# A change to a kernel

A Trainium2 kernel in raw Bass. Each change is traced through the code before it is run; then its result is given, and at the end why.

## The inputs

From the reference program:

~~~python
D_MODEL = 1024
BATCH = 1
SEQ = 256
DEPTH = 2
D_BRANCH = 512
M_HEADS = 4
M_HEAD_DIM = D_BRANCH // M_HEADS
M_CHUNK = 64
M_CONV = 4
R_BLOCKS = 8
R_BLOCK_DIM = D_BRANCH // R_BLOCKS
R_CONV = 4
R_C = 8.0
A_HEADS = 8
A_HEAD_DIM = D_BRANCH // A_HEADS
IDX_HEADS = 8
IDX_DIM = 64
TOPK_MAX = 256
Q_BLOCK = 128
ROPE_THETA = 10000.0
D_FF = 3 * D_MODEL
FFN_CONV = 3
EPS = 1e-6
IN_SPLITS = (
    2 * D_BRANCH,
    D_BRANCH,
    D_BRANCH,
    M_HEADS,
    M_HEADS,
    D_BRANCH,
    D_BRANCH,
    D_BRANCH,
    D_BRANCH,
    D_BRANCH,
    IDX_HEADS * IDX_DIM,
    IDX_DIM,
    IDX_HEADS,
    3 * D_MODEL,
)
N_IN = sum(IN_SPLITS)
DEPTH_2 = 1
D_MIX = 2 * D_MODEL
D_SSD = D_MIX // 2
D_SC = D_MIX - D_SSD
SSD_HEADDIM = 64
SSD_HEADS = D_SSD // SSD_HEADDIM
SSD_GROUPS = 4
SSD_HPG = SSD_HEADS // SSD_GROUPS
SSD_STATE = 128
SSD_CONV = 4
D_XBC = D_SSD + 2 * SSD_GROUPS * SSD_STATE
CHUNK = 128
SC_GROUPS = 16
SC_CONV = 3
N_META = 16
META_PAD = CHUNK - N_META
def setup_inputs(seed=0):
    out = dict(first_inputs(seed))
    for name, value in second_inputs(seed + 1).items():
        if name != "x":
            out[name + "_2"] = value
    return out
def setup_inputs(seed=0):
    import zlib
    import numpy as np
    out = dict(_drawn_inputs(seed))
    spreads = {}
    factors = {'mlstm_i_bias': 64.0,
     'rglru_b_a': 7.557,
     'rglru_b_x': 3.866,
     'ssd_norm_2': 10.044,
     'sc_norm_2': 11.072,
     'router_group_b_2': 24.818,
     'router_expert_b_2': 39.574,
     'norm_final_2': 8.067,
     'mlstm_conv_b': 2.917,
     'mlstm_norm': 2.784,
     'ssd_conv_b_2': 3.128,
     'norm_ffn_2': 7.451}
    for name, (base, spread) in spreads.items():
        noise = np.random.default_rng([zlib.crc32(name.encode()), seed]).standard_normal(out[name].shape)
        drawn = base * np.exp(spread * noise) if base else spread * noise
        out[name] = __import__('jax').numpy.asarray(drawn.astype(out[name].dtype))
    for name, factor in factors.items():
        out[name] = (out[name] * factor).astype(out[name].dtype)
    return out
~~~

## The kernel

This version passes the check below. Parts that the changes do not touch are left out, as marked.

~~~python
import math
from contextlib import ExitStack
import numpy as np
import concourse.bass as bass
from concourse import mybir
F32 = mybir.dt.float32
F32R = mybir.dt.float32r
I32 = mybir.dt.int32
ALU = mybir.AluOpType
ACT = mybir.ActivationFunctionType
AX_X = mybir.AxisListType.X
P = 128
T = 256
D = 1024
KT = D // P
DEPTH = 2
# ... lines 17 to 21 left out
HEADS_A = 8
# ... lines 23 to 27 left out
M_NORM, M_CW, M_CB, M_G, M_RW, M_RB, M_BA, M_BX, M_LAM, M_IB, M_FB, M_N = (
    0, 8, 40, 48, 52, 68, 72, 76, 80, 84, 85, 86)
F_CW, F_CB, F_NORM, F_N = 0, 72, 96, 104
# ... lines 31 to 61 left out
META = 16
TM = META + T
# ... lines 64 to 68 left out
IN_2 = len(SECTION_2)
# ... lines 70 to 72 left out
SLOTS = 5 * P
# ... lines 74 to 77 left out
MOE = [("G", 0, 0), ("G", 0, 1), ("U", 0, 0), ("U", 0, 1)]
# ... lines 79 to 86 left out
Q_NFIN, Q_NMIX, Q_CW, Q_CB, Q_D, Q_G, Q_SW, Q_SG, Q_NFF, Q_NOUT, Q_DT, Q_AL, Q_RB, Q_N = (
    0, 8, 16, 80, 96, 104, 112, 136, 144, 152, 160, 161, 162, 163)
SPAN = ((0, 0, T), (P - META, T, T - P + META), (2 * P - META, 2 * T - P + META, META))
# ... lines 90 to 97 stand in the diff
def mlstm_parts(c, parts):
    return [(part, (c - 20 - part) // 2) for part in sorted(parts, reverse=True)
# ... lines 100 to 107 left out
COUNT = dict(
# ... lines 109 to 112 left out
    squares=8, squares_added=2, sum_done=2, std_ready=2, scaled=16, act_hi=8, act_lo=8, x_ready=8,
# ... lines 114 to 123 left out
def program(nc, xT, positions, par_1, consts, w_in, w_a, w_x, w_branch, w_out, ffn_up, ffn_down,
            par_2, mask_2, metaT, w_in_2, w_out_2, w_group, w_expert, e_gate, e_up, e_down, out):
    ctx = ExitStack()
    with ctx:
        first, second, mid, moe = ExitStack(), ExitStack(), ExitStack(), ExitStack()
        def sb(name, shape, dt=F32, scope=ctx):
            return scope.enter_context(nc.sbuf_tensor(name, shape, dt))
        psum = [ctx.enter_context(nc.psum_tensor(f"bank{i}", [P, 512], F32)) for i in range(8)]
        main = psum[0:2]
        sem = {n: ctx.enter_context(nc.semaphore(n)) for n in COUNT}
# ... lines 134 to 147 left out
        ones = sb("ones", [P, T])
        eps = sb("eps", [P, 1])
# ... lines 150 to 164 left out
        hx = sb("hx", [P, KT, TM], scope=second)
        nf2 = sb("nf2", [P, KT * TM], scope=second)
        p2 = second.enter_context(nc.sbuf_tensor("p2", [P, Q_N], F32, side="right"))
        w_route = second.enter_context(nc.sbuf_tensor("w_route", [P, KT, 20], F32, side="right"))
        act2_h = sb("act2_h", [P, KT, TM], F32R, mid)
        act2_l = sb("act2_l", [P, KT, TM], F32R, mid)
        y2_h = sb("y2_h", [P, 2 * KT, T], F32R, mid)
        y2_l = sb("y2_l", [P, 2 * KT, T], F32R, mid)
# ... lines 173 to 182 left out
        spare_w = sb("spare_w", [P, 2048], scope=moe)
        xt_h = sb("xt_h", [P, KT, SLOTS], F32R, moe)
        xt_l = sb("xt_l", [P, KT, SLOTS], F32R, moe)
        ut_h = sb("ut_h", [P, 2, D], F32R, moe)
        ut_l = sb("ut_l", [P, 2, D], F32R, moe)
# ... lines 188 to 193 left out
        tri = sb("tri", [P, P], scope=moe)
        diag = sb("diag", [20, 20], scope=moe)
        first_of = sb("first_of", [P, PER_GROUP], scope=moe)
        norm2_m = sb("norm2_m", [P, 2, T], scope=moe)
        small_m = sb("small_m", [P, 256], scope=moe)
# ... lines 199 to 210 left out
        ident = cst[:, K_ID:K_ID + P]
# ... lines 212 to 248 left out
        def at2(col, *shape, of=None):
            n = int(np.prod(shape))
            ap = (work2 if of is None else of)[:, col:col + n]
            if len(shape) == 1:
                return ap
            names = "abcd"[:len(shape)]
            return ap.rearrange(f"p ({' '.join(names)}) -> p {' '.join(names)}",
                                **{a: s for a, s in zip(names[1:], shape[1:])})
        o = 0
        norm_f2 = at2(0, KT, TM, of=nf2)
# ... lines 259 to 286 left out
        fin_std, fin_r = norm2_m[:, 0, :], norm2_m[:, 1, :]
        rt = at2(0, 2, 20, of=small_m)
        route = [at2(40 + 8 * i, 2, 4, of=small_m) for i in range(8)]
        rcol = [at2(104 + 2 * i, 2, of=small_m) for i in range(12)]
# ... lines 291 to 296 stand in the diff
        raw_m = [w_raw[i][:] for i in order] + [x_t[:].rearrange("p k t -> p (k t)"), spare_w[:]]
        hi_m, lo_m = ([w[i][:] for i in order] + [x[:]] for w, x in ((w_hi, w_hi_m), (w_lo, w_lo_m)))
        def need(eng, name, L, k):
            v = L * COUNT[name] + k
            if not isinstance(v, int) or v > 0:
                eng.wait_ge(sem[name], v)
        class Own:
# ... lines 304 to 308 left out
            def settle(self):
                self.eng.wait_ge(self.sem, self.base + self.k)
# ... lines 311 to 353 left out
        def mixed_out(eng):
            need(eng, "group_done", DEPTH, 2 * MIX_2)
        block = ctx.enter_context(nc.Block())
        @block.sync
        def _(sp):
# ... lines 359 to 416 left out
            def load_moe(i, src):
                if i < RING:
                    lower_done(sp, DEPTH, MIX_2 - RING + i)
                elif i == RING:
# ... lines 421 to 427 stand in the diff
                    .then_inc(sem[moe_landed(i)], 16)
            def layer(L, next_source):
                load(L, 2, source(L, 2))
                sp.wait_ge(sem["zeros_ready"], 1)
# ... lines 432 to 436 left out
                if isinstance(L, int):
                    need(sp, "y_lo", L, 5)
                    for dst, src in ((p2[:], par_2), (mask2[:], mask_2),
                                     (meta[:], metaT.rearrange("(k p) t -> p k t", p=P)),
                                     (w_route[:, :, 0:4], w_group[0].rearrange("(k p) n -> p k n", p=P)),
                                     (w_route[:, :, 4:20], w_expert[0].rearrange("(k p) n -> p k n", p=P)),
                                     (dt_w[:], w_in_2[0][:, COL_2["dt"]:COL_2["dt"] + HEADS_S]
                                      .rearrange("(k p) n -> p k n", p=P))):
                        sp.dma_start(dst, src).then_inc(sem["par_2"], 16)
                with sp.Fori(0, N_FF - 1) as n:
                    load(L, MIX + 2, ffn_source(L, 0, n + 1), n)
                    load(L, MIX + 3, ffn_source(L, 1, n + 1), n)
                    load(L, MIX + 4, ffn_source(L, 2, n), n)
# ... lines 450 to 453 left out
            sp.dma_start(x_t[:], xT.rearrange("(k p) t -> p k t", p=P)).then_inc(sem["x_loaded"], 16)
            load(0, 1, source(0, 1))
            sp.dma_start(par_all[:], par_1.rearrange("l p n -> p l n")).then_inc(sem["par_loaded"], 16)
# ... lines 457 to 461 left out
            for i, (kind, e, half) in enumerate(MOE):
                if (kind, e, half) == ("G", 4 * PER_GROUP, 0):
                    sp.wait_ge(sem["route_dve"], ROUTE_OVER)
# ... lines 465 to 471 stand in the diff
        @block.gpsimd
        def _(pool):
# ... lines 474 to 479 left out
            nc.gpsimd.memset(ones[:], 1.0).then_inc(sem["zeros_ready"], 1)
            def split(L, c):
                need(pool, "hi_ready", L, c + 1)
                nc.gpsimd.tensor_tensor(w_lo[c % RING][:], w_raw[c % RING][:], w_hi[c % RING][:].bitcast(F32),
                                        ALU.subtract).then_inc(sem[f"lo_ready{c % RING}"], 1)
            def layer(L):
# ... lines 486 to 488 left out
                for c in range(MIX - 1):
                    if 4 <= c <= 9:
                        i = c - 4
                        dst = (qi, q_c, k_c)[i // 2][:, 2 * (i % 2):2 * (i % 2) + 2, :]
# ... lines 493 to 506 left out
            pool.wait_ge(sem["par_loaded"], 16)
            pool.wait_ge(sem["setup_act"], 2)
            with pool.Fori(0, DEPTH) as L:
                layer(L)
# ... lines 511 to 516 stand in the diff
            def moe_split(i):
                h = i % SPLITS
                need(pool, "hi_ready", DEPTH, MIX_2 + i + 1)
                nc.gpsimd.tensor_tensor(lo_m[h][:, CUT:2048], raw_m[i % RAWS][:, CUT:2048],
                                        hi_m[h][:, CUT:2048].bitcast(F32), ALU.subtract)\
                    .then_inc(sem[moe_lowered(i)], 1)
# ... lines 523 to 525 left out
            nc.gpsimd.tensor_scalar(diag[:], ident[0:20, 0:20], p2[0:20, Q_RB:Q_RB + 1], None, ALU.mult)\
                .then_inc(sem["moe_consts"], 1)
            nc.gpsimd.tensor_scalar(tri[:], cst[:, K_CAUS:K_CAUS + P], 0.0, None, ALU.is_equal)\
                .then_inc(sem["moe_consts"], 1)
            nc.gpsimd.iota(first_of[:], [[P, PER_GROUP]], base=0, channel_multiplier=0,
# ... lines 531 to 544 stand in the diff
            own = Own(act, "own_act")
            A = nc.scalar.activation
            def split(L, c, n=0):
                need(act, landed(c), L, 16 * n + 16 * (c // RING + 1))
                slot_free(act, L, c, n)
                nc.scalar.copy(w_hi[c % RING][:], w_raw[c % RING][:]).then_inc(sem["hi_ready"], 1)
            def norm(L, which):
                own(A(spare_act, eps[:], ACT.Sqrt))
                for i in range(4):
                    need(act, "x_ready", L, i + 1 if which else 0)
                    A(norm_f[:, 2 * i:2 * i + 2, :], x_t[:, 2 * i:2 * i + 2, :], ACT.Square)\
                        .then_inc(sem["squares"], 1)
                need(act, "sum_done", L, which + 1)
                A(sums_std, psum[7][:, 0:T], ACT.Sqrt, bias=eps[:], scale=1.0 / D).then_inc(sem["std_ready"], 1)
                for i in range(4):
                    need(act, "scaled", L, 8 * which + 2 * i + 2)
                    nc.scalar.copy(act_h[:, 2 * i:2 * i + 2, :], norm_f[:, 2 * i:2 * i + 2, :])\
                        .then_inc(sem["act_hi"], 1)
            def evacuate(L, c):
# ... lines 564 to 569 left out
                if kind in ("rx", "mqk"):
                    dst, w, b, n = (lru_x, M_RW + 3 * 4, M_RB, 0) if kind == "rx" else (mqk, M_CW + 3 * 8, M_CB, 2)
                    for h in range(2):
                        j = 2 * i + h
                        ins = A(dst[:, j, :], ps[:, h, :], ACT.Identity, bias=pm[:, b + j:b + j + 1],
                                scale=pm[:, w + j:w + j + 1])
# ... lines 576 to 626 left out
                               ps[:].rearrange("p (h t) -> p h t", h=4)).then_inc(sem["turned"], 1)
# ... lines 628 to 778 left out
            def deviation(n, out, width):
                need(act, "sum_done", DEPTH, n + 1)
                A(out, psum[7][:, 0:width], ACT.Sqrt, bias=eps[:], scale=1.0 / D).then_inc(sem["std_ready"], 1)
# ... lines 782 to 785 left out
                        .then_inc(sem["act_hi"], 1)
# ... lines 787 to 865 left out
            def moe_upper(i):
                moe_land_done(act, i)
                moe_slot_free(act, i)
                nc.scalar.copy(hi_m[i % SPLITS], raw_m[i % RAWS]).then_inc(sem["hi_ready"], 1)
# ... lines 870 to 874 left out
            def moe_hidden(e):
                need(act, "turn_done", DEPTH, TURNED_MOE + e + 1)
                nc.scalar.copy(ht_h[:], psum[2][:].rearrange("p (f t) -> p f t", f=4)).then_inc(sem["ff_hi"], 1)
            def moe_out(q):
                need(act, "group_done", DEPTH, 2 * MIX_2 + MOE.index(("D", 4 * q + 3, 1)) + 1)
                if q:
                    need(act, "bank_done", DEPTH, 4 * q)
                for b in range(2):
                    nc.scalar.copy(o_h[:, b * 512:b * 512 + 512], psum[3 + b][:]).then_inc(sem["merged_hi"], 1)
            act.wait_ge(sem["par_2"], 96)
            for i in range(4):
                act.wait_ge(sem["x_ready"], 8 * (DEPTH - 1) + 4 + i + 1)
                A(norm_f2[:, 2 * i:2 * i + 2, 0:T], x_t[:, 2 * i:2 * i + 2, :], ACT.Square)\
                    .then_inc(sem["squares"], 1)
            deviation(0, norm2_std[:, 0:T], T)
            for i in range(4):
                need(act, "scaled", DEPTH, 2 * i + 2)
                act.wait_ge(sem["meta_ready"], 1)
                A(norm_f2[:, 2 * i:2 * i + 2, :], hx[:, 2 * i:2 * i + 2, :], ACT.Square)\
                    .then_inc(sem["squares"], 1)
# ... lines 895 to 906 left out
            for i in range(4):
# ... lines 908 to 931 stand in the diff
                if (kind, half) == ("G", 1):
# ... lines 933 to 935 left out
                if (kind, e, half) == ("U", 0, 1):
                    for n in range(3):
# ... lines 938 to 940 left out
                        nc.scalar.copy(slots_t[:, q:q + w, :], psum[(5, 7, 5)[n]][:, 0:w * T]
                                       .rearrange("p (q t) -> p q t", q=w)).then_inc(sem["turned"], 1)
# ... lines 943 to 948 left out
            for i in range(4):
# ... lines 950 to 956 stand in the diff
            V = nc.vector
            STT = nc.vector.scalar_tensor_tensor
            def step(ins):
                own(ins)
                own.settle()
# ... lines 962 to 970 left out
            def split(L, c, n=0):
                need(dve, "hi_ready", L, 3 * n + (c + 1))
                V.tensor_tensor(w_lo[c % RING][:], w_raw[c % RING][:], w_hi[c % RING][:].bitcast(F32),
                                ALU.subtract).then_inc(sem[f"lo_ready{c % RING}"], 1)
            def add_squares(L, n, sq):
                for i in (1, 2, 3):
                    need(dve, "squares", L, 4 * n + i + 1)
                    step(V.tensor_tensor(sq[:, 0:2, :], sq[:, 0:2, :], sq[:, 2 * i:2 * i + 2, :], ALU.add))
                V.tensor_tensor(sq[:, 0, :], sq[:, 0, :], sq[:, 1, :], ALU.add).then_inc(sem["squares_added"], 1)
# ... lines 980 to 988 left out
                                ALU.mult, ALU.mult).then_inc(sem["scaled"], 1)
# ... lines 990 to 993 left out
                            .then_inc(sem["act_lo"], 1)
# ... lines 995 to 1281 left out
                    .then_inc(sem["ff_prod"], 1)
# ... lines 1283 to 1356 left out
            def split_2(c):
# ... lines 1358 to 1365 stand in the diff
                    if i < 4:
                        for k in (2 * i, 2 * i + 1):
                            STT(dst(k), src(k), p2[:, gain + k:gain + k + 1], r, ALU.mult, ALU.mult)\
                                .then_inc(sem["scaled"], 1)
                    if i and lower:
                        need(dve, "act_hi", DEPTH, 4 * (n - 1) + i)
                        V.tensor_tensor(act2_l[:, 2 * i - 2:2 * i, 0:width], norm_f2[:, 2 * i - 2:2 * i, 0:width],
                                        act2_h[:, 2 * i - 2:2 * i, 0:width].bitcast(F32), ALU.subtract)\
                            .then_inc(sem["act_lo"], 1)
            def evacuate_2(c):
                kind, i = SECTION_2[c]
                if kind in ("x", "B", "C"):
                    dst, k0 = {"x": (xs, 0), "B": (b_s, 8), "C": (c_s, 12)}[kind]
# ... lines 1379 to 1527 left out
            def add_out(c):
                m = 2 * (c - IN_2 - 4)
                need(dve, "group_done", DEPTH, 2 * c + 2)
                V.tensor_tensor(hx[:, m:m + 2, META:TM], hx[:, m:m + 2, META:TM],
                                psum[m // 2][:].rearrange("p (b t) -> p b t", b=2), ALU.add)\
                    .then_inc(sem["x2_ready"], 1)
# ... lines 1534 to 1543 left out
            def moe_split(i):
                h = i % SPLITS
                need(dve, "hi_ready", DEPTH, MIX_2 + i + 1)
# ... lines 1547 to 1559 stand in the diff
                step(V.reduce_sum(rcol[7], route[2], AX_X))
# ... lines 1561 to 1568 stand in the diff
                step(V.tensor_tensor(rcol[7], rcol[7], rcol[8], ALU.add))
                for s in range(2):
                    V.tensor_scalar(slots[:, s, :], place[:], rcol[7][:, s:s + 1], None, ALU.is_equal)\
                        .then_inc(sem["route_dve"], 1)
            def route_experts():
                step(STT(counts, counts, float(P), first_of[:], ALU.is_gt, ALU.mult))
                step(V.reduce_sum(over_f, counts, AX_X))
                V.tensor_scalar(over[:], over_f, float(PER_GROUP) / P, None, ALU.mult).then_inc(sem["route_dve"], 1)
# ... lines 1577 to 1582 left out
                first_hit(route[2], rcol[2], route[4], rcol[1])
                step(STT(route[3], route[4], -BIG, route[2], ALU.mult, ALU.add))
# ... lines 1585 to 1593 stand in the diff
                step(V.tensor_tensor(rcol[10], rcol[6], rcol[4], ALU.mult))
                step(V.tensor_tensor(route[4], route[4], bc4(rcol[6]), ALU.mult))
                step(V.tensor_tensor(route[5], route[5], bc4(rcol[10]), ALU.mult))
                V.tensor_tensor(route[4], route[4], route[5], ALU.add).then_inc(sem["route_dve"], 1)
            def slot_weights():
                dve.wait_ge(sem["route_pe"], ROUTE_CSLOT)
                step(V.tensor_copy(c_slot, psum[6][:, 0:PASSES]))
            def moe_product(e, i):
# ... lines 1602 to 1605 left out
                STT(m_hf[:], m_sg[:], c_slot[:, e:e + 1], psum[1][:], ALU.mult, ALU.mult).then_inc(sem["ff_prod"], 1)
            def moe_hidden(e):
                need(dve, "ff_hi", DEPTH, e + 1)
                V.tensor_tensor(ht_l[:], psum[2][:].rearrange("p (f t) -> p f t", f=4), ht_h[:].bitcast(F32),
                                ALU.subtract).then_inc(sem["ff_lo"], 1)
            def moe_out(q):
                for b in range(2):
                    need(dve, "merged_hi", DEPTH, 2 * q + b + 1)
                    cs = slice(b * 512, b * 512 + 512)
                    V.tensor_tensor(o_l[:, cs], psum[3 + b][:], o_h[:, cs].bitcast(F32), ALU.subtract)\
                        .then_inc(sem["merged_lo"], 1)
            def moe_add(q, pieces):
                for i in pieces:
                    need(dve, "bank_done", DEPTH, 4 * q + i + 1)
                    V.tensor_tensor(hx[:, 2 * i:2 * i + 2, META:TM], hx[:, 2 * i:2 * i + 2, META:TM],
                                    psum[SCATTER[i]][:].rearrange("p (b t) -> p b t", b=2), ALU.add)\
                        .then_inc(sem["x2_ready"], 1)
            dve.wait_ge(sem["par_2"], 96)
            scale_2(0, lambda k: x_t[:, k, :], Q_NFIN, norm2_std[:, 0:T], norm2_r[:, 0:T],
                    lambda k: hx[:, k, META:TM], T)
            scale_2(1, lambda k: hx[:, k, :], Q_NMIX, norm2_std, norm2_r, lambda k: norm_f2[:, k, :], TM, True)
            split_2(2)
            for c in range(MIX_2):
# ... lines 1629 to 1635 left out
                        split_2(c + RING)
                elif c < MIX_2 - 1:
# ... lines 1638 to 1658 stand in the diff
                    moe_hidden(e - 1)
                if (kind, half) == ("U", 1):
# ... lines 1661 to 1669 left out
                if i + SPLITS < len(MOE):
                    moe_split(i + SPLITS)
# ... lines 1672 to 1678 stand in the diff
            def product(out, a_hi, a_lo, b_hi, b_lo, first, last):
                mm(out, a_hi, b_hi, start=first, stop=False, skip_group_check=True)
# ... lines 1681 to 1819 left out
                ins.then_inc(sem["turn_done"], 1)
# ... lines 1821 to 1933 left out
            def sum_squares(n, width):
                need(pe, "squares_added", DEPTH, n + 1)
                mm(psum[7][:, 0:width], ones[:, 0:P], norm_f2[:, 0, 0:width], start=True, stop=True)\
                    .then_inc(sem["sum_done"], 1)
# ... lines 1938 to 1997 left out
            def side_2(c):
# ... lines 1999 to 2041 left out
                for i in at_step(SC_STEPS, c, 0):
                    pe.wait_ge(sem["sc_sq"], i + 1)
                    for b in range(2):
# ... lines 2045 to 2080 stand in the diff
                            head, tail = s == 0 and x is ut_h, s == 1 and x is ut_l
                            mm(psum[4 + k // 4][:, (k % 4) * P:(k % 4) * P + P], of, slots[:, s, 4 * P:SLOTS],
                               start=head and k % 4 == 0, stop=tail, skip_group_check=True)
                            ins = mm(psum[k % 4][:], of, slots[:, s, 0:4 * P], start=head, stop=tail,
                                     skip_group_check=True)
                    ins.then_inc(sem["gathered"], 1)
            def slot_tables():
                pe.wait_ge(sem["route_dve"], ROUTE_COMBINE)
                for q in range(5):
                    for s in range(2):
                        ins = mm(psum[6][:, 4 * q:4 * q + 4], slots[:, s, q * P:q * P + P].bitcast(F32),
                                 route[4][:, s, :], start=s == 0, stop=s == 1, skip_group_check=True)
# ... lines 2093 to 2101 stand in the diff
                            ins = nc.tensor.transpose(psum[(5, 7, 5)[n]][:, o:o + P],
                                                      slots[:, s, q * P:q * P + P].bitcast(F32), ident)
                    ins.then_inc(sem["turn_done"], 1)
            def moe_up(i, kind, e, half):
                moe_lower_done(pe, i)
                if half == 0:
# ... lines 2108 to 2121 stand in the diff
            def moe_turn(e):
                need(pe, "ff_prod", DEPTH, e + 1)
# ... lines 2124 to 2130 stand in the diff
                    ins = nc.tensor.transpose(psum[2][:, f * P:f * P + P], m_hf[:, f * P:f * P + P], ident)
                ins.then_inc(sem["turn_done"], 1)
            def moe_down(i, e, half):
                moe_lower_done(pe, i)
# ... lines 2135 to 2141 stand in the diff
                whi, wlo = (w[h].rearrange("p (t c) -> p t c", t=2) for w in (hi_m, lo_m))
                for t in range(2):
                    f = 2 * half + t
                    for b in range(2):
                        cs = slice(b * 512, b * 512 + 512)
                        ins = product(psum[3 + b][:], ht_h[:, f, :], ht_l[:, f, :], whi[:, t, cs], wlo[:, t, cs],
                                      e % 4 == 0 and f == 0, e % 4 == 3 and f == 3)
                ins.then_inc(sem["group_done"], 1)
# ... lines 2150 to 2156 stand in the diff
                    elif q:
                        pe.wait_ge(sem["x2_ready"], 4 + 4 * (q - 1) + i + 1)
                    bank = psum[SCATTER[i]]
                    for b in range(2):
                        cs = slice((2 * i + b) * P, (2 * i + b) * P + P)
                        mm(bank[:, b * T:b * T + T], o_h[:, cs], slots_t[:, q, :], start=b == 0, stop=False,
                           skip_group_check=True)
                        ins = mm(bank[:, b * T:b * T + T], o_l[:, cs], slots_t[:, q, :], start=False, stop=True,
                                 skip_group_check=True)
                    ins.then_inc(sem["bank_done"], 1)
            sum_squares(0, T)
            sum_squares(1, TM)
# ... lines 2169 to 2177 stand in the diff
                    moe_down(i, e, half)
                else:
# ... lines 2180 to 2186 left out
                if (kind, half) == ("U", 1) and e % 4 == 1 and e > 4:
                    moe_scatter(e // 4 - 1, (3,))
# ... lines 2189 to 2195 stand in the diff
def _rows(pieces):
# ... lines 2197 to 2220 left out
def _arrays(d):
# ... lines 2222 to 2229 left out
    par_2 = np.concatenate(
# ... lines 2231 to 2258 left out
~~~

## The check

Each version is built for the chip and then run in the instruction-level simulator with its race detector on. The run must end, and the outputs must be finite and agree with the reference within bounds. A version can fail by a data race, a semaphore race, a deadlock, NaN or inf, wrong values, a read of memory that it has not written, or a refusal by the build. The simulator fills memory that was never written with NaN and refuses most reads of bytes that still belong to an earlier tile. The race detector takes semaphore waits and drains, with what follows from them, as order. Queue order serves between TensorE's matmuls and transposes, except in the row-tile case below; on another engine it does not order a compute instruction's write after an earlier compute instruction's read, whatever the distance. It also counts as data races, when nothing orders them, two engines on one PSUM bank and 32-partition quadrant, reads included; two matmuls from different row tiles of one tiling mode into one bank and quadrant; and two Pool instructions in which different Q7 cores both read or both write the same 16 partitions, the cores being counted from each operand's start partition. A wait on an engine's compute instruction covers its earlier compute instructions. Most reads of SBUF or PSUM bytes last written under another tensor's name are refused, padding included.

## Change 1, to the kernel above

~~~diff
--- before.py
+++ after.py
@@ -90,8 +90,8 @@
 S_COLS = SPAN[2][1] + META
 def evacuations_2(c, dve):
     return 2 * sum(1 for i in range(c) if (SECTION_2[i][0] in DVE_EVACUATES_2) == dve)
-ROUTE_MAX, ROUTE_HOT, ROUTE_SLOTS, ROUTE_OVER, ROUTE_PAIR, ROUTE_COMBINE = 1, 2, 4, 5, 6, 7
-ROUTE_LOGITS, ROUTE_RANK, ROUTE_CSLOT = 1, 2, 3
+ROUTE_SCALE, ROUTE_MAX, ROUTE_HOT, ROUTE_SLOTS, ROUTE_OVER, ROUTE_PAIR, ROUTE_COMBINE = 1, 2, 3, 5, 6, 7, 8
+ROUTE_BIAS, ROUTE_LOGITS, ROUTE_RANK, ROUTE_CSLOT = 1, 2, 3, 4
 TURNED_MOE = 7
 MERGE = max(WB)
 ML_ROWS, ML_EXP, ML_NUM, ML_MEAN, ML_SQUARE, ML_STD, ML_SPLIT = 0, 1, 2, 3, 4, 5, 6
@@ -291,6 +291,8 @@
         c_slot = at2(128, PASSES, of=small_m)
         counts = at2(148, PER_GROUP, of=small_m)
         over_f = at2(152, 1, of=small_m)
+        token_std, token_r = at2(154, 2, of=small_m), at2(156, 2, of=small_m)
+        route_bias = at2(160, 20, of=small_m)
         o_h, o_l = ut_h[:, 0, :], ut_h[:, 1, :]
         slots_t = ut_l[:].rearrange("p s d -> p (s d)")[:, 0:5 * T].rearrange("p (q t) -> p q t", q=5)
         order = (2, 0, 1)
@@ -421,7 +423,7 @@
                     sp.wait_ge(sem["y2_lo"], 4)
                 elif i == RING + 1:
                     mixed_out(sp)
-                    sp.wait_ge(sem["ut_lo"], 4)
+                    sp.wait_ge(sem["ut_lo"], 2)
                 else:
                     moe_lower_done(sp, i - RAWS)
                 sp.dma_start(raw_m[i % RAWS].rearrange("p (t c) -> p t c", t=2), src)\
@@ -465,7 +467,7 @@
                     of_over = sp.value_load(over[0:1, 0:1], min_val=0, max_val=3 * PER_GROUP)
                 load_moe(i, expert_source(e if e < 4 * PER_GROUP else of_over + (e - 4 * PER_GROUP), kind, half))
             for i in range(4):
-                need(sp, "scaled", DEPTH, 8 + 8 + 8 + 2 * i + 2)
+                need(sp, "scaled", DEPTH, 8 + 8 + 2 * i + 2)
                 sp.dma_start(out.rearrange("(k p) t -> p k t", p=P)[:, 2 * i:2 * i + 2, :],
                              norm_f2[:, 2 * i:2 * i + 2, 0:T]).then_inc(sem["stored"], 16)
             sp.wait_ge(sem["stored"], 64)
@@ -511,6 +513,8 @@
             pool.wait_ge(sem["par_2"], 96)
             pool.wait_ge(sem["x_ready"], DEPTH * 8)
             nc.gpsimd.tensor_copy(hx[:, :, 0:META], meta[:]).then_inc(sem["meta_ready"], 1)
+            nc.gpsimd.tensor_tensor(w_route[:], w_route[:], p2[:, Q_NFF:Q_NFF + KT].unsqueeze(2)
+                                    .to_broadcast([P, KT, 20]), ALU.mult).then_inc(sem["moe_consts"], 1)
             for c in range(MIX_2 - 1):
                 if pool_splits(c + RING, MIX_2):
                     split(DEPTH, c + RING)
@@ -531,14 +535,11 @@
                            allow_small_or_imprecise_dtypes=True).then_inc(sem["moe_consts"], 1)
             nc.gpsimd.iota(place[:], [[1, SLOTS]], base=0, channel_multiplier=0,
                            allow_small_or_imprecise_dtypes=True).then_inc(sem["moe_consts"], 1)
-            moe_split(2)
-            moe_split(3)
-            for n, (half, s) in enumerate(((0, 0), (0, 1), (1, 0), (1, 1))):
-                need(pool, "turned", DEPTH, n + 1)
-                cs = slice(half * 512, half * 512 + 512)
-                nc.gpsimd.tensor_tensor(ut_l[:, s, cs], spare_w[:, s * D + half * 512:s * D + half * 512 + 512],
-                                        ut_h[:, s, cs].bitcast(F32), ALU.subtract).then_inc(sem["ut_lo"], 1)
-            for i in range(4, len(MOE)):
+            for s in range(2):
+                need(pool, "turned", DEPTH, 2 * s + 2)
+                nc.gpsimd.tensor_tensor(ut_l[:, s, 0:512], spare_w[:, s * 512:s * 512 + 512],
+                                        ut_h[:, s, 0:512].bitcast(F32), ALU.subtract).then_inc(sem["ut_lo"], 1)
+            for i in range(2, len(MOE)):
                 moe_split(i)
         @block.scalar
         def _(act):
@@ -908,24 +909,27 @@
                 act.wait_ge(sem["x2_ready"], i + 1)
                 A(norm_f2[:, 2 * i:2 * i + 2, 0:T], hx[:, 2 * i:2 * i + 2, META:TM], ACT.Square)\
                     .then_inc(sem["squares"], 1)
-            mixed_out(act)
-            deviation(2, fin_std, T)
-            moe_upper(2)
-            moe_upper(3)
+            act.wait_ge(sem["route_pe"], ROUTE_LOGITS)
+            A(token_std, psum[0][:, 40:42], ACT.Sqrt, bias=eps[:], scale=1.0 / D).then_inc(sem["route_act"], 1)
+            act.wait_ge(sem["route_dve"], ROUTE_SCALE)
             for n, (half, s) in enumerate(((0, 0), (0, 1), (1, 0), (1, 1))):
                 need(act, "turn_done", DEPTH, n + 1)
-                own(nc.scalar.copy(ut_h[:, s, half * 512:half * 512 + 512], psum[n][:]))
-                own.settle()
-                nc.scalar.copy(spare_w[:, s * D + half * 512:s * D + half * 512 + 512], psum[n][:])\
+                A(ut_h[:, s, half * 512:half * 512 + 512], psum[4 + n][:], ACT.Copy, scale=token_r[:, s:s + 1])\
                     .then_inc(sem["turned"], 1)
+                if half == 0:
+                    A(spare_w[:, s * 512:s * 512 + 512], psum[4 + n][:], ACT.Copy, scale=token_r[:, s:s + 1])\
+                        .then_inc(sem["turned"], 1)
+            moe_upper(2)
+            for k in range(KT):
+                act.wait_ge(sem["gathered"], k + 1)
+                A(xt_h[:, k, 0:4 * P], psum[k % 4][:], ACT.Copy, scale=p2[:, Q_NFF + k:Q_NFF + k + 1])\
+                    .then_inc(sem["act_hi"], 1)
+            moe_upper(3)
+            for k in range(KT):
+                A(xt_h[:, k, 4 * P:SLOTS], psum[4 + k // 4][:, (k % 4) * P:(k % 4) * P + P], ACT.Copy,
+                  scale=p2[:, Q_NFF + k:Q_NFF + k + 1]).then_inc(sem["act_hi"], 1)
             act.wait_ge(sem["route_dve"], ROUTE_MAX)
             A(route[0], route[0], ACT.Exp).then_inc(sem["route_act"], 1)
-            for k in range(KT):
-                act.wait_ge(sem["gathered"], k + 1)
-                nc.scalar.copy(xt_h[:, k, 0:4 * P], psum[k % 4][:]).then_inc(sem["act_hi"], 1)
-                if k % 4 == 3:
-                    nc.scalar.copy(xt_h[:, k - 3:k + 1, 4 * P:SLOTS], psum[4 + k // 4][:]
-                                   .rearrange("p (k t) -> p k t", k=4)).then_inc(sem["act_hi"], 1)
             act.wait_ge(sem["route_dve"], ROUTE_PAIR)
             A(rcol[4], rcol[4], ACT.Exp).then_inc(sem["route_act"], 1)
             for i, (kind, e, half) in enumerate(MOE):
@@ -950,7 +954,7 @@
                 act.wait_ge(sem["x2_ready"], 4 + 16 + i + 1)
                 A(norm_f2[:, 2 * i:2 * i + 2, 0:T], hx[:, 2 * i:2 * i + 2, META:TM], ACT.Square)\
                     .then_inc(sem["squares"], 1)
-            deviation(3, fin_std, T)
+            deviation(2, fin_std, T)
         @block.vector
         def _(dve):
             own = Own(dve, "own_dve")
@@ -1358,8 +1362,8 @@
                 need(dve, "hi_ready", DEPTH, c + 1)
                 V.tensor_tensor(w_lo[c % RING][:], w_raw[c % RING][:], w_hi[c % RING][:].bitcast(F32),
                                 ALU.subtract).then_inc(sem[f"lo_ready{c % RING}"], 1)
-            def scale_2(n, src, gain, std, r, dst, width, lower=False):
-                add_squares(DEPTH, n, norm_f2[:, :, 0:width])
+            def scale_2(n, src, gain, std, r, dst, width, lower=False, squared=0):
+                add_squares(DEPTH, squared or n, norm_f2[:, :, 0:width])
                 need(dve, "std_ready", DEPTH, n + 1)
                 step(V.reciprocal(r, std))
                 for i in range(5):
@@ -1547,13 +1551,21 @@
                 V.tensor_tensor(lo_m[h][:, 0:CUT], raw_m[i % RAWS][:, 0:CUT], hi_m[h][:, 0:CUT].bitcast(F32),
                                 ALU.subtract).then_inc(sem[moe_lowered(i)], 1)
             def route_groups():
-                dve.wait_ge(sem["route_pe"], ROUTE_LOGITS)
-                step(V.tensor_copy(rt, psum[6][:, 0:40].rearrange("p (s j) -> p s j", s=2)))
+                dve.wait_ge(sem["route_pe"], ROUTE_BIAS)
+                own(V.tensor_copy(route_bias, psum[1][:, 0:20]))
+                dve.wait_ge(sem["route_act"], 1)
+                V.reciprocal(token_r, token_std).then_inc(sem["route_dve"], 1)
+                dve.wait_ge(sem["route_dve"], ROUTE_SCALE)
+                own.settle()
+                for s in range(2):
+                    own(STT(rt[:, s, :], psum[0][:, 20 * s:20 * s + 20], token_r[:, s:s + 1], route_bias,
+                            ALU.mult, ALU.add))
+                own.settle()
                 g = rt[:, :, 0:4]
                 step(V.reduce_max(rcol[0], g, AX_X))
                 V.tensor_tensor(route[0], g, bc4(rcol[0]), ALU.subtract).then_inc(sem["route_dve"], 1)
                 first_hit(g, rcol[0], route[1], rcol[1])
-                dve.wait_ge(sem["moe_consts"], 4)
+                dve.wait_ge(sem["moe_consts"], 5)
                 V.tensor_tensor(route[2], route[1], first_of[:].unsqueeze(1).to_broadcast([P, 2, PER_GROUP]),
                                 ALU.mult).then_inc(sem["route_dve"], 1)
                 dve.wait_ge(sem["route_dve"], ROUTE_HOT)
@@ -1561,8 +1573,8 @@
                 own(V.tensor_scalar(rcol[8], rcol[7], -1.0, 3.0 * P, ALU.mult, ALU.add))
                 step(V.tensor_scalar(rcol[7], rcol[7], -1.0, None, ALU.add))
                 dve.wait_ge(sem["route_pe"], ROUTE_RANK)
-                step(V.tensor_tensor(route[3], route[1], psum[7][:, 0:8].rearrange("p (s g) -> p s g", s=2), ALU.mult))
-                own(V.tensor_copy(counts, psum[7][:, 8:12]))
+                step(V.tensor_tensor(route[3], route[1], psum[2][:, 0:8].rearrange("p (s g) -> p s g", s=2), ALU.mult))
+                own(V.tensor_copy(counts, psum[2][:, 8:12]))
                 step(V.reduce_sum(rcol[9], route[3], AX_X))
                 own(V.tensor_tensor(rcol[7], rcol[7], rcol[9], ALU.add))
                 step(STT(rcol[8], rcol[9], float(P), rcol[8], ALU.is_gt, ALU.mult))
@@ -1585,9 +1597,9 @@
                 step(V.reduce_max(rcol[3], route[3], AX_X))
                 V.tensor_tensor(rcol[4], rcol[3], rcol[2], ALU.subtract).then_inc(sem["route_dve"], 1)
                 first_hit(route[3], rcol[3], route[5], rcol[1])
-                dve.wait_ge(sem["route_act"], 1)
+                dve.wait_ge(sem["route_act"], 2)
                 step(V.reduce_sum(rcol[5], route[0], AX_X))
-                dve.wait_ge(sem["route_act"], 2)
+                dve.wait_ge(sem["route_act"], 3)
                 step(V.tensor_scalar(rcol[6], rcol[4], 1.0, None, ALU.add))
                 step(V.tensor_tensor(rcol[6], rcol[6], rcol[5], ALU.mult))
                 step(V.reciprocal(rcol[6], rcol[6]))
@@ -1638,21 +1650,22 @@
                     moe_split(c + RING - MIX_2)
                 side_2(c)
             mixed_out(dve)
-            scale_2(2, lambda k: hx[:, k, META:TM], Q_NFF, fin_std, fin_r, lambda k: norm_f2[:, k, 0:T], T)
+            route_groups()
+            for s in range(2):
+                need(dve, "turned", DEPTH, 5 + s)
+                STT(ut_l[:, s, 512:D], psum[6 + s][:], token_r[:, s:s + 1], ut_h[:, s, 512:D].bitcast(F32),
+                    ALU.mult, ALU.subtract).then_inc(sem["act_lo"], 1)
             moe_split(2)
-            route_groups()
+            for k in range(KT):
+                need(dve, "act_hi", DEPTH, 4 + k + 1)
+                STT(xt_l[:, k, 0:4 * P], psum[k % 4][:], p2[:, Q_NFF + k:Q_NFF + k + 1],
+                    xt_h[:, k, 0:4 * P].bitcast(F32), ALU.mult, ALU.subtract).then_inc(sem["act_lo"], 1)
             moe_split(3)
             for k in range(KT):
-                n = k + k // 4
-                need(dve, "act_hi", DEPTH, 4 + n + 1)
-                V.tensor_tensor(xt_l[:, k, 0:4 * P], psum[k % 4][:], xt_h[:, k, 0:4 * P].bitcast(F32), ALU.subtract)\
-                    .then_inc(sem["act_lo"], 1)
-                if k % 4 == 3:
-                    need(dve, "act_hi", DEPTH, 4 + n + 2)
-                    V.tensor_tensor(xt_l[:, k - 3:k + 1, 4 * P:SLOTS],
-                                    psum[4 + k // 4][:].rearrange("p (k t) -> p k t", k=4),
-                                    xt_h[:, k - 3:k + 1, 4 * P:SLOTS].bitcast(F32), ALU.subtract)\
-                        .then_inc(sem["act_lo"], 1)
+                need(dve, "act_hi", DEPTH, 4 + KT + k + 1)
+                STT(xt_l[:, k, 4 * P:SLOTS], psum[4 + k // 4][:, (k % 4) * P:(k % 4) * P + P],
+                    p2[:, Q_NFF + k:Q_NFF + k + 1], xt_h[:, k, 4 * P:SLOTS].bitcast(F32),
+                    ALU.mult, ALU.subtract).then_inc(sem["act_lo"], 1)
             route_experts()
             for i, (kind, e, half) in enumerate(MOE):
                 if (kind, half) == ("G", 1) and e:
@@ -1672,7 +1685,7 @@
             moe_hidden(PASSES - 1)
             moe_out(4)
             moe_add(4, (0, 1, 2, 3))
-            scale_2(3, lambda k: hx[:, k, META:TM], Q_NOUT, fin_std, fin_r, lambda k: norm_f2[:, k, 0:T], T)
+            scale_2(2, lambda k: hx[:, k, META:TM], Q_NOUT, fin_std, fin_r, lambda k: norm_f2[:, k, 0:T], T, squared=3)
         @block.tensor
         def _(pe):
             mm = nc.tensor.matmul
@@ -2045,36 +2058,44 @@
                         ins = mm(psum[4 + i % 2][:, b * T:b * T + T], cst[:, K_ONE64:K_ONE64 + P],
                                  sc_s[i % 2][:, b, :], start=True, stop=True)
                     ins.then_inc(sem["sc_sum"], 1)
-            def route_():
-                pe.wait_ge(sem["moe_consts"], 1)
+            def route_logits(i):
+                pe.wait_ge(sem["x2_ready"], i + 1)
                 for s in range(2):
-                    mm(psum[6][:, 20 * s:20 * s + 20], ones[0:20, 0:P], diag[:], start=s == 0, stop=False,
-                       skip_group_check=True)
-                for k in range(KT):
-                    need(pe, "scaled", DEPTH, 16 + k + 1)
+                    at_s = slice(META + s * P, META + s * P + P)
+                    for k in (2 * i, 2 * i + 1):
+                        ins = nc.tensor.transpose(psum[4 + 2 * (i // 2) + s][:, (k % 4) * P:(k % 4) * P + P],
+                                                  hx[:, k, at_s], ident)
+                    if i % 2:
+                        ins.then_inc(sem["turn_done"], 1)
+                if i == 0:
+                    pe.wait_ge(sem["moe_consts"], 1)
+                for k in (2 * i, 2 * i + 1):
                     for s in range(2):
-                        ins = mm(psum[6][:, 20 * s:20 * s + 20], norm_f2[:, k, s * P:s * P + P], w_route[:, k, :],
+                        mm(psum[0][:, 20 * s:20 * s + 20], hx[:, k, META + s * P:META + s * P + P], w_route[:, k, :],
+                           start=k == 0 and s == 0, stop=k == KT - 1, skip_group_check=True)
+            def route_sums(i):
+                need(pe, "squares", DEPTH, 8 + i + 1)
+                for k in (2 * i, 2 * i + 1):
+                    for s in range(2):
+                        ins = mm(psum[0][:, 40 + s:41 + s], norm_f2[:, k, s * P:s * P + P], ones[:, 0:1],
                                  start=False, stop=k == KT - 1, skip_group_check=True)
-                ins.then_inc(sem["route_pe"], 1)
-                for n, (half, s) in enumerate(((0, 0), (0, 1), (1, 0), (1, 1))):
-                    for j in range(4):
-                        ins = nc.tensor.transpose(psum[n][:, j * P:j * P + P],
-                                                  norm_f2[:, 4 * half + j, s * P:s * P + P], ident)
-                    ins.then_inc(sem["turn_done"], 1)
+                if i == 3:
+                    ins.then_inc(sem["route_pe"], 1)
+            def route_ranks():
                 pe.wait_ge(sem["route_dve"], ROUTE_HOT)
-                mm(psum[7][:, 0:4], tri[:], route_hot[:, 0, :], start=True, stop=True, skip_group_check=True)
-                mm(psum[7][:, 4:8], tri[:], route_hot[:, 1, :], start=False, stop=False, skip_group_check=True)
-                mm(psum[7][:, 4:8], ones[:, 0:P], route_hot[:, 0, :], start=False, stop=True, skip_group_check=True)
-                mm(psum[7][:, 8:12], ones[:, 0:P], route_hot[:, 0, :], start=False, stop=False, skip_group_check=True)
-                mm(psum[7][:, 8:12], ones[:, 0:P], route_hot[:, 1, :], start=False, stop=True, skip_group_check=True)\
+                mm(psum[2][:, 0:4], tri[:], route_hot[:, 0, :], start=True, stop=True, skip_group_check=True)
+                mm(psum[2][:, 4:8], tri[:], route_hot[:, 1, :], start=False, stop=False, skip_group_check=True)
+                mm(psum[2][:, 4:8], ones[:, 0:P], route_hot[:, 0, :], start=False, stop=True, skip_group_check=True)
+                mm(psum[2][:, 8:12], ones[:, 0:P], route_hot[:, 0, :], start=False, stop=False, skip_group_check=True)
+                mm(psum[2][:, 8:12], ones[:, 0:P], route_hot[:, 1, :], start=False, stop=True, skip_group_check=True)\
                     .then_inc(sem["route_pe"], 1)
             def gather():
                 for k in range(KT):
                     if k == 0:
                         pe.wait_ge(sem["route_dve"], ROUTE_SLOTS)
-                        pe.wait_ge(sem["ut_lo"], 4)
+                        pe.wait_ge(sem["ut_lo"], 2)
                     if k >= 4:
-                        need(pe, "act_lo", DEPTH, 4 + k - 3)
+                        need(pe, "act_lo", DEPTH, 4 + 2 + k - 3)
                     for s in range(2):
                         for x in (ut_h, ut_l):
                             of = x[:, s, 256 * (k // 2) + k % 2:256 * (k // 2) + 256:2]
@@ -2093,9 +2114,9 @@
                 ins.then_inc(sem["route_pe"], 1)
                 for n in range(3):
                     if n == 0:
-                        need(pe, "act_lo", DEPTH, 4 + 10)
+                        need(pe, "act_lo", DEPTH, 4 + 18)
                     if n == 2:
-                        need(pe, "turned", DEPTH, 4 + 1)
+                        need(pe, "turned", DEPTH, 6 + 1)
                     for q in (2 * n, 2 * n + 1)[:2 if n < 2 else 1]:
                         for s in range(2):
                             o = (q % 2) * T + s * P
@@ -2108,14 +2129,14 @@
                     if kind == "G" and e:
                         need(pe, "ff_gelu", DEPTH, e)
                     if kind == "U":
-                        need(pe, "ff_prod", DEPTH, e) if e else need(pe, "act_lo", DEPTH, 4 + 7)
+                        need(pe, "ff_prod", DEPTH, e) if e else need(pe, "act_lo", DEPTH, 4 + 2 + 6)
                 h = i % SPLITS
                 whi, wlo = (w[h].rearrange("p (k c) -> p k c", k=4) for w in (hi_m, lo_m))
                 ts = slice((e // 4) * P, (e // 4) * P + P)
                 for j in range(4):
                     k = 4 * half + j
                     if kind == "G" and e == 0:
-                        need(pe, "act_lo", DEPTH, 4 + max(6, k + k // 4 + 1))
+                        need(pe, "act_lo", DEPTH, 4 + 2 + max(5, k + 1))
                     ins = product(psum["GU".index(kind)][:], xt_h[:, k, ts], xt_l[:, k, ts], whi[:, j, :], wlo[:, j, :],
                                   k == 0, k == KT - 1)
                 ins.then_inc(sem["group_done"], 1)
@@ -2124,7 +2145,7 @@
                 if e:
                     need(pe, "ff_lo", DEPTH, e)
                 else:
-                    need(pe, "act_lo", DEPTH, 4 + 8)
+                    need(pe, "act_lo", DEPTH, 4 + 2 + 7)
                 if e % 4 == 1 and e > 4:
                     pe.wait_ge(sem["x2_ready"], 4 + e - 1)
                 for f in range(4):
@@ -2135,7 +2156,7 @@
                 if half == 0:
                     need(pe, "ff_lo", DEPTH, e + 1)
                     if e == 0:
-                        need(pe, "act_lo", DEPTH, 4 + 10)
+                        need(pe, "act_lo", DEPTH, 4 + 18)
                     elif e % 4 == 0:
                         need(pe, "merged_lo", DEPTH, e // 2)
                 h = i % SPLITS
@@ -2150,7 +2171,7 @@
             def moe_scatter(q, pieces):
                 need(pe, "merged_lo", DEPTH, 2 * q + 2)
                 if q == 0:
-                    need(pe, "turned", DEPTH, 4 + 3)
+                    need(pe, "turned", DEPTH, 6 + 3)
                 for i in pieces:
                     if i == 3:
                         need(pe, "ff_lo", DEPTH, min(4 * q + 5, PASSES))
@@ -2169,9 +2190,16 @@
             for c in range(MIX_2):
                 chunk_2(c)
                 side_2(c)
-            sum_squares(2, T)
+                if c >= IN_2 + 5:
+                    route_logits(c - IN_2 - 5)
+            for i in range(3):
+                route_sums(i)
+            route_logits(3)
+            pe.wait_ge(sem["moe_consts"], 2)
+            mm(psum[1][:, 0:20], ones[0:20, 0:P], diag[:], start=True, stop=True).then_inc(sem["route_pe"], 1)
+            route_sums(3)
             route_hot = route[1]
-            route_()
+            route_ranks()
             gather()
             for i, (kind, e, half) in enumerate(MOE):
                 if kind == "D":
@@ -2189,7 +2217,7 @@
                 if (kind, e, half) == ("D", PASSES - 2, 1):
                     moe_turn(e + 1)
             moe_scatter(4, (0, 1, 2, 3))
-            sum_squares(3, T)
+            sum_squares(2, T)
 def _by_partition(v):
     v = np.asarray(v)
     return np.ascontiguousarray(v.reshape(-1, P).T)
~~~

### Trace

1. The diff in order.
 - ROUTE_* constants: one more route_dve step (SCALE=1, the rest up by one) and one more route_pe step (BIAS=1).
 - `token_std`, `token_r`, `route_bias`: small_m columns 154 to 180 of 256.
 - SP: the spare_w load waits for ut_lo 2; the stores wait for one fewer scaled group.
 - Pool: w_route is multiplied by the gain (a new first moe_consts); ut_l only for columns 0:512.
 - ACT: root of psum[0][:,40:42]; scaled copies from banks 4 to 7; gathered evacuation with gain, the slot tail now one copy per k.
 - DVE: scale_2 gets `squared`; bias, token_r and logits in route_groups; ut_l upper halves from banks 6 and 7; xt_l in 16 steps.
 - PE: route_logits, route_sums, bias in bank 1, ranks in bank 2, new act_lo and turned counts; sum_squares(2) at the end.

2. Route counters. DVE increments: token_r 1, max 2, hot 3, two slots 4 and 5, over 6, pair 7, combine 8. These match the constants. PE: the bias matmul gives 1, route_sums(3) gives 2, ranks 3, slot tables 4. ACT: root 1, Exp 2, Exp 3; DVE waits for 1, 2, 3. All agree.

3. moe_consts: w_route 1, diag 2, tri 3, then the two iotas 4 and 5. PE waits for 1 before using w_route and 2 before diag; DVE waits for 5. The w_route multiply follows `pool.wait_ge(sem["par_2"], 96)`, six DMAs of 16, so its source is loaded. Both operands are SBUF, legal for Pool.

4. Does route_logits collide with add_out? For i=0, x2_ready ≥ 1 means DVE has finished reading bank 0. The matmul with `start=k == 0 and s == 0` clears the bank's bits, so the later columns 20:40 and 40:42 overwrite first and then add. Transposes go to banks 4, 5 (i=0,1) and 6, 7 (i=2,3), turn_done at i=1 twice and i=3 twice; ACT's `psum[4 + n]` with n=0..3 matches. Earlier users of banks 4 to 7 in side_2 are left out and stay unjudged.

5. Bank 0 among engines: ACT reads it after route_pe 2, and DVE reads it only after `dve.wait_ge(sem["route_act"], 1)` and the token_r step. The gather writes it after ROUTE_SLOTS, so these accesses are ordered. Bank 1 (bias) is read by DVE after route_pe 1; ranks in bank 2 follow x2_ready 4, and DVE reads them after ROUTE_RANK.

6. turned: n=0 gives 1, 2; n=1 gives 3, 4; n=2 gives 5; n=3 gives 6. Pool waits for 2 and 4, DVE for 5 and 6. While DVE reads bank 6, ACT is at bank 7, a different bank. For bank 7, turned 6 has come and ACT makes no second read of it. No conflict here. The gather for k=0..3 reads ut columns 0:512, covered by ut_lo 2; for k=4, act_lo 4+2+1 covers the DVE halves too.

7. First part of the gathered evacuation. ACT copies psum[k%4] and increments act_hi; DVE waits for 4+k+1, then reads the same bank. ACT moves to the next bank; when it returns to bank 0 at k=4 it waits for gathered 5, which follows PE's wait on act_lo 7, that is, DVE's k=0. Ordered.

8. Second part: are the tails of banks 4 and 5 equally ordered? ACT:
 `for k in range(KT): A(xt_h[:, k, 4 * P:SLOTS], psum[4 + k // 4][:, (k % 4) * P:(k % 4) * P + P], ...)` with act_hi and no wait inside.
 DVE: `need(dve, "act_hi", DEPTH, 4 + KT + k + 1)`, then a read of `psum[4 + k // 4]`.
 At k=0, ACT reads bank 4 columns 0:128 and gives 4+9. DVE then may read bank 4 columns 0:128. ACT's k=1 reads bank 4 columns 128:256 at once; nothing makes it wait for DVE's k=0, nor DVE for ACT's k=1. The same holds for k=1 against ACT's k=2 and 3, and in bank 5 for k=4..6 against k=5..7. All 128 partitions are involved, so each quadrant coincides.

9. Could another edge order them? ACT's next waits after moe_upper(3) are ROUTE_MAX, already met, and ROUTE_PAIR, after the tail loop. DVE's wait covers only ACT's instruction k and earlier. The removed code made one ACT copy of four tiles, so a single act_hi covered the whole bank. The Trainium skill's PSUM page states that two engines on one bank and quadrant collide even at disjoint columns and even when both read. The check counts this as a data race.

10. Gain layout. gather takes `256 * (k // 2) + k % 2 ... :2`, so partition p of xt tile k is feature 256(k//2)+2p+k%2. The new scale is `p2[:, Q_NFF + k:...]`, the same columns that multiply w_route, loaded as "(k p) n -> p k n", so feature 128k+p. At k=0, p=1 the data is feature 2 and the gain feature 1. Unless norm_ffn_2 is uniform (its draw is not printed), expert inputs are wrong. This shows only in the final comparison.

11. Ends of the chain: act_lo totals 2+8+8=18, as `4 + 18` asks. Moe_up for k asks 4+2+max(5,k+1), at least the first-part DVE step of that k. With e=0, ts is slots 0:128, inside 4*P, so the tail is not needed yet. The bank 0 write by G needs DVE's k=4, act_lo 4+2+5: met. Bank 1 for U asks 6 (k=5) and bank 2 for the turn asks 7 (k=6). Final norm: squares 4*3, squares_added 3, sum_done 3, std_ready 3, scaled 8+8+2i+2. No cycle appears.

12. Weighing: the tail loops leave ACT and DVE unordered on banks 4 and 5 on every schedule, and the race detector meets that during the run. The misplaced gain would give wrong values but is compared only after the run. Forecast: a PSUM bank race between ACT's tail copy k+1 and DVE's tail subtraction k.

Verdict before the run: it fails with a data race (chance of passing: 3 in 100).

### Result

The version failed with a data race.

~~~text
PsumBankConflict: PSUM bank conflict (core 0): DVE READ(bank4) and the earlier Activation READ(bank4) both use PSUM bank 4, partitions 0-31, and nothing orders them: the earlier instruction is Activation instruction #708 and engine DVE is only synchronized with Activation instructions through #705.
Prior Instruction I-2329 : ACT Activation out=[dt.float32r@xt_h_set+2432:[[5120, 128], [1, 128]]] in=[dt.float32@bank4_set+384:[[512, 128], [1, 128]], 0, dt.float32@p2_set+147:[[163, 128], [1, 1]], 0] func=ActivationFunctionType.Copy  update:S[act_hi]++1
Current Instruction I-4654 : DVE TensorScalarPtr wait:S[act_hi]>=29 out=[dt.float32r@xt_l_set+512:[[5120, 128], [1, 128]]] in=[dt.float32@bank4_set:[[512, 128], [1, 128]], dt.float32@p2_set+144:[[163, 128], [1, 1]], dt.float32@xt_h_set+512:[[5120, 128], [1, 128]]] op0=AluOpType.mult reverse0=False op1=AluOpType.subtract reverse1=False apply_transpose=False is_tensor_scalar_addr=False is_scalar_tensor_tensor=True is_tensor_tensor_scan=False negate_second_output=False  update:S[act_lo]++1
~~~

## Trying a fix

Step 8 found it: ACT #708 is the k=3 tail copy (bank4+384), the DVE read is k=0, waiting for `act_hi` 29, which covers #705. DVE must wait for the bank's fourth copy. Step 10's gain permutation is mended too.

~~~diff
--- before.py
+++ after.py
@@ -132,4 +132,5 @@
         main = psum[0:2]
         sem = {n: ctx.enter_context(nc.semaphore(n)) for n in COUNT}
+        sem["gain_in"] = ctx.enter_context(nc.semaphore("gain_in"))
         for n in ("x_loaded", "const_loaded", "pos_loaded", "par_loaded", "setup_dve", "setup_act", "zeros_ready",
                   "own_pool", "stored", "small_2", "par_2", "meta_ready", "rows_hi", "rows_lo",
@@ -294,4 +295,7 @@
         token_std, token_r = at2(154, 2, of=small_m), at2(156, 2, of=small_m)
         route_bias = at2(160, 20, of=small_m)
+        gain_x = at2(180, 2, 7, of=small_m)
+        def expert_gain(k):
+            return gain_x[:, k % 2, 2 * (k // 2):2 * (k // 2) + 1]
         o_h, o_l = ut_h[:, 0, :], ut_h[:, 1, :]
         slots_t = ut_l[:].rearrange("p s d -> p (s d)")[:, 0:5 * T].rearrange("p (q t) -> p q t", q=5)
@@ -425,4 +429,8 @@
                     mixed_out(sp)
                     sp.wait_ge(sem["ut_lo"], 2)
+                    for h in range(2):
+                        sp.dma_start(gain_x[64 * h:64 * h + 64, :, :],
+                                     par_2[:, Q_NFF + h:Q_NFF + h + 7].rearrange("(p b) n -> p b n", b=2))\
+                            .then_inc(sem["gain_in"], 16)
                 else:
                     moe_lower_done(sp, i - RAWS)
@@ -921,12 +929,13 @@
                         .then_inc(sem["turned"], 1)
             moe_upper(2)
+            act.wait_ge(sem["gain_in"], 32)
             for k in range(KT):
                 act.wait_ge(sem["gathered"], k + 1)
-                A(xt_h[:, k, 0:4 * P], psum[k % 4][:], ACT.Copy, scale=p2[:, Q_NFF + k:Q_NFF + k + 1])\
+                A(xt_h[:, k, 0:4 * P], psum[k % 4][:], ACT.Copy, scale=expert_gain(k))\
                     .then_inc(sem["act_hi"], 1)
             moe_upper(3)
             for k in range(KT):
                 A(xt_h[:, k, 4 * P:SLOTS], psum[4 + k // 4][:, (k % 4) * P:(k % 4) * P + P], ACT.Copy,
-                  scale=p2[:, Q_NFF + k:Q_NFF + k + 1]).then_inc(sem["act_hi"], 1)
+                  scale=expert_gain(k)).then_inc(sem["act_hi"], 1)
             act.wait_ge(sem["route_dve"], ROUTE_MAX)
             A(route[0], route[0], ACT.Exp).then_inc(sem["route_act"], 1)
@@ -1659,11 +1668,11 @@
             for k in range(KT):
                 need(dve, "act_hi", DEPTH, 4 + k + 1)
-                STT(xt_l[:, k, 0:4 * P], psum[k % 4][:], p2[:, Q_NFF + k:Q_NFF + k + 1],
+                STT(xt_l[:, k, 0:4 * P], psum[k % 4][:], expert_gain(k),
                     xt_h[:, k, 0:4 * P].bitcast(F32), ALU.mult, ALU.subtract).then_inc(sem["act_lo"], 1)
             moe_split(3)
             for k in range(KT):
-                need(dve, "act_hi", DEPTH, 4 + KT + k + 1)
+                need(dve, "act_hi", DEPTH, 4 + KT + 4 * (k // 4) + 4)
                 STT(xt_l[:, k, 4 * P:SLOTS], psum[4 + k // 4][:, (k % 4) * P:(k % 4) * P + P],
-                    p2[:, Q_NFF + k:Q_NFF + k + 1], xt_h[:, k, 4 * P:SLOTS].bitcast(F32),
+                    expert_gain(k), xt_h[:, k, 4 * P:SLOTS].bitcast(F32),
                     ALU.mult, ALU.subtract).then_inc(sem["act_lo"], 1)
             route_experts()
~~~

DVE now reads bank 4 only after ACT's four copies of it, while ACT may read bank 5, and likewise for bank 5; no count changes. The two gain DMAs fill columns 180 to 194 of `small_m` after `ut_lo` 2, so its former users are done, and ACT waits for 32 before scaling. SP reaches them without any gathered tile, so no cycle appears. Risks are the small strided DMA form and left-out users of banks 4 to 7. Chance of passing: 77 in 100.

The patched version passed the check.

The run confirms that the patched version has no reported race and agrees with the reference; it was not run on a chip. Waiting for all four copies of a bank cures the race and gives up the overlap of ACT and DVE inside that bank only. Both hunks ran together, so the pass does not show that the gain hunk was needed. That `small_m`'s former users are done rests partly on left-out lines.

## Why change 1 failed

The deciding rule, in the message and in the Trainium skill's PSUM page, is bank × quadrant: reads against reads count, and disjoint columns do not help. In the earlier kernel one ACT copy took all four tiles of a bank, so its single `act_hi` protected the DVE read.

A chip would be harmed where the two reads overlap: that page measured ScalarE-read with VectorE-read raising `PSUM_COLLISION`, with readers mostly getting wrong data.

The trace in hindsight. Step 8 decided it, and step 9 ruled out another ordering edge. Step 12 forecast ACT copy k+1 against DVE step k; the run met a pair further apart, inside the same unordered set.

Step 10's second fault holds by the code for a gain that varies from feature to feature. Its wrong values were not seen, since the race stopped the run first, and the draw of `norm_ffn_2` is not printed. The patched version permutes the gain and agrees with the reference, but no run kept the old gain with the race cured.

Step 4 left earlier users of banks 4 to 7 in left-out lines open; the patched version's run reported no conflict there.

To carry over. When one PSUM evacuation is split into several instructions on ScalarE with VectorE reading behind it, check that each VectorE wait covers every ScalarE access to that bank and quadrant that is not itself ordered after the VectorE read, not just the same columns.
